# A change to a kernel

A Trainium2 kernel in raw Bass. Each change is traced through the code before it is run; then its result is given, and at the end why.

## The inputs

From the reference program:

~~~python
D_MODEL = 1024
BATCH = 1
SEQ = 256
DEPTH = 1
CTX_LEN = 256
GRID_W = 64
D_MIX = D_MODEL
RW_WIDTH = D_MIX // 2
RW_HEAD = 64
RW_HEADS = RW_WIDTH // RW_HEAD
DECAY_LORA = 64
AAA_LORA = 64
MLA_WIDTH = D_MIX - RW_WIDTH
MLA_HEADS = 8
QK_NOPE = 64
QK_ROPE = 32
QK_DIM = QK_NOPE + QK_ROPE
V_HEAD = MLA_WIDTH // MLA_HEADS
Q_LORA = 384
KV_LORA = 256
AXIS_DIM = QK_ROPE // 2
ROPE_THETA = 10000.0
Q_BLOCK = 128
NORM_EPS = 1e-6
LNX_EPS = 64e-5
ATTN_SCALE = QK_DIM ** -0.5
N_SHIFT = 3 * RW_WIDTH + 2 * DECAY_LORA + 2 * AAA_LORA
MLA_LAT = Q_LORA + KV_LORA + QK_ROPE
D_IN = N_SHIFT + RW_WIDTH + MLA_LAT + MLA_WIDTH
SPLITS = (N_SHIFT, N_SHIFT + RW_WIDTH, N_SHIFT + RW_WIDTH + MLA_LAT)
DEPTH_2 = 2
CHUNK = 64
SSM_WIDTH = D_MODEL // 4
SSM_GROUP = 16
SSM_GROUPS = SSM_WIDTH // SSM_GROUP
SSM_STATE = 64
GMLP_WIDTH = D_MODEL // 4
GMLP_HEADS = 4
GMLP_HEAD_DIM = GMLP_WIDTH // GMLP_HEADS
GMLP_WINDOW = 128
DIFF_WIDTH = D_MODEL // 2
DIFF_HEADS = 4
CONV_WIDTH = 3
def setup_inputs(seed=0):
    out = dict(first_inputs(seed))
    for name, value in second_inputs(seed + 1).items():
        if name != "x":
            out[name + "_2"] = value
    return out
def setup_inputs(seed=0):
    import zlib
    import numpy as np
    out = dict(_drawn_inputs(seed))
    spreads = {}
    factors = {'rw_w2': 8.0,
     'rw_a0': 7.277,
     'rw_kk': 5.737,
     'rw_ka': 6.059,
     'rw_lnx_g': 4.962,
     'rw_lnx_b': 8.0,
     'mla_q_norm_g': 8.0,
     'mla_kv_norm_g': 8.0,
     'mla_w_uq': 2.908,
     'ssm_a_re_2': 64.0,
     'ssm_a_im_2': 29.216,
     'ssm_log_dt_2': 29.504,
     'ssm_b_re_2': 40.856,
     'ssm_b_im_2': 43.128,
     'ssm_c_re_2': 40.608,
     'ssm_c_im_2': 41.2,
     'ssm_b_glu_2': 43.393,
     'gmlp_v_g_2': 5.746,
     'gmlp_b_s_2': 5.228,
     'q_norm_g_2': 4.509,
     'k_norm_g_2': 4.938,
     'subln_g_2': 4.937,
     'ffn_norm_g_2': 3.231,
     'conv_b_2': 3.173}
    for name, (base, spread) in spreads.items():
        noise = np.random.default_rng([zlib.crc32(name.encode()), seed]).standard_normal(out[name].shape)
        drawn = base * np.exp(spread * noise) if base else spread * noise
        out[name] = jnp.asarray(drawn.astype(out[name].dtype))
    for name, factor in factors.items():
        out[name] = (out[name] * factor).astype(out[name].dtype)
    return out
~~~

## The kernel

This version passes the check below. Parts that the changes do not touch are left out, as marked.

~~~python
from contextlib import ExitStack
from itertools import count as count_from
import math
import numpy as np
import concourse.bass as bass
from concourse import mybir
ALU = mybir.AluOpType
ACT = mybir.ActivationFunctionType
F32 = mybir.dt.float32
U8 = mybir.dt.uint8
AX_X = mybir.AxisListType.X
MUL, ADD, SUB, MAX, POW = ALU.mult, ALU.add, ALU.subtract, ALU.max, ALU.pow
P = 128
D = 1024
SEQ = 256
KD = D // P
RW, HEAD, HEADS = 512, 64, 8
RB = RW // P
N_SHIFT = 3 * RW + 256
Q_LORA, KV_LORA, ROPE = 384, 256, 32
QK = 96
ATTN_SCALE = QK ** -0.5
LNX_EPS = 64e-5
EPS = 1e-6
DECAY = math.exp(-0.5)
DEPTH = 2
SSM, GROUPS, STATE = 256, 16, 64
ST = GROUPS * STATE // P
D_FF = 2816
FB = D_FF // P
PAIRS = 2
UP_TILES = FB // PAIRS
DOWN_K = 4
DOWN_TILES = -(-FB // DOWN_K)
RING_1, RING_2 = 3, 4
SLOT = KD * 512
TWO_PI = 2.0 * math.pi
TWO_PI_DOWN = 6.2831845
ROUND = 1.5 * 2.0 ** 23
PI_PARTS = (6.28125, 0.0019350051879882812, TWO_PI - 6.28125 - 0.0019350051879882812)
GELU_C = math.sqrt(2.0 / math.pi)
# ... lines 42 to 47 left out
    at = 0
# ... lines 49 to 52 left out
CONST = {}
at = 0
# ... lines 55 to 60 left out
N_CONST = at
def shape_constants():
    c = np.zeros((P, N_CONST), np.float32)
    i = np.arange(P)
    def put(name, a):
        c[:a.shape[0], CONST[name]:CONST[name] + a.shape[1]] = a
# ... lines 67 to 85 left out
    put("time", np.tile(np.arange(256, dtype=np.float32), (P, 1)))
# ... lines 87 to 95 left out
    late = np.zeros((1, 256), np.float32)
# ... lines 97 to 103 left out
    tiles = []
    def add(name, src, k, cols):
        s = src.rearrange("(k p) n -> p k n", p=P)
        half = (k + 1) // 2
        tiles.append((name, [((0, half * cols), (half, cols), s[:, 0:half, :]), ((half * cols, k * cols), (k - half, cols), s[:, half:k, :])]))
    def add_ada(n):
        add(("ada", n), w["ada_w"][0, :, 512 * n:512 * n + 512], KD, 512)
# ... lines 111 to 138 left out
PROJ = [[("w", 0, 0, 128, 512), ("a", 0, 128, 128, 512), ("g", 0, 256, 128, 256), ("g", 1, 384, 128, 256)],
# ... lines 140 to 145 left out
MU_BLOCK = {"r": 0, "k": 4, "v": 8, "w": 12, "a": 13}
SHIFTED = [(k, i) for tile in PROJ for k, i, *_ in tile if k in MU_BLOCK]
GATES = [(k, i) for tile in PROJ for k, i, *_ in tile if k in ("g", "gm")]
LATENTS = [(k, i) for tile in PROJ for k, i, *_ in tile if k in ("cq", "ckv", "kr")]
US = {key: n + 1 for n, key in enumerate(SHIFTED)}
ORDER = ((2, 3, 0, 1), (3, 2, 1, 0))
LEVELS = 6
SEMAPHORES = """angle_raw a_bar_sc act_T angle b_spread bk_ch bonus_in c0 c_masked c_silu c_tanh consts crow d_bias d_hat d_rstd d_var
 d_w decays derived dt_exp e_made g_tanh gelu_in gelu_tanh h0 hp_pads k_tok kk_rn kk_sq kkf lam_exp lam_sum
 levels lora lw_in m_bias m_prob mix_gmlp mix_rw mix_ssm mod_cols out_done p2_load pads params_1 params_2 q2
 q_tok qk_rot qk_rstd qk_var rotated rotated_used rstd_1 rstd_a rstd_f rstd_lat s_in s_out scanned sine ssq ssq_a
 ssq_f tables u_theta us var_1 var_a var_f vec_step vg_n vg_rstd vg_var weights_used x1 x_in xs xs_a y_cubic
 y_gelu y_hat y_rstd y_tanh y_var""".split()
def build(nc, w, consts, levels, out):
    tiles = weight_tiles(w)
# ... lines 161 to 170 left out
    with ExitStack() as ctx:
        def sb(name, shape, dt=F32):
            return ctx.enter_context(nc.sbuf_tensor(name, shape, dt))
# ... lines 174 to 180 left out
        small = sb("small", [P, 512])
        NW = 30600
        work = sb("work", [P, NW])
        def take_work(at, *shape):
            n = int(np.prod(shape))
            assert at + n <= NW, (at, n)
            v = work[:, at:at + n]
            if len(shape) > 1:
                names = "abcd"[:len(shape)]
                v = v.rearrange(f"p ({' '.join(names)}) -> p {' '.join(names)}", **{k: m for k, m in zip(names, shape)})
            return v
        def C(name, n=P, rows=P):
            return con[0:rows, CONST[name]:CONST[name] + n]
        def col(name, n=1, i=0):
            a = COLS_1[name] + i
            return prm[:, a:a + n]
        bank = [ctx.enter_context(nc.psum_tensor(f"bank{b}", [P, 512], F32)) for b in range(8)]
        S = {n: ctx.enter_context(nc.semaphore(n)) for n in SEMAPHORES}
        bank_full = [ctx.enter_context(nc.semaphore(f"bank_full{b}")) for b in range(8)]
        bank_free = [ctx.enter_context(nc.semaphore(f"bank_free{b}")) for b in range(8)]
        slot_full = [ctx.enter_context(nc.semaphore(f"slot_full{s}")) for s in range(RING_2)]
        turns = {"short": 0, "long": 0}
        place = {}
        def turn(key, pool="short"):
            first, n = (0, 6) if pool == "short" else (6, 2)
            b, use = first + turns[pool] % n, turns[pool] // n
            turns[pool] += 1
            assert key not in place, key
            place[key] = (b, use + 1)
            return bank_free[b], use
        def bank_of(key):
            return bank[place[key][0]]
        def filling(key):
            return bank_full[place[key][0]], 1
        def when_full(key):
            return bank_full[place[key][0]], place[key][1]
        def emptying(key):
            return bank_free[place[key][0]], 1
        def when_empty(key):
            return bank_free[place[key][0]], place[key][1]
        vec_steps = count_from(1)
        def slot(n):
            s = slot_of[n]
            return ring[:, s * SLOT:(s + 1) * SLOT] if s < RING_1 else work[:, NW - (RING_2 - s) * SLOT:NW - (RING_2 - s - 1) * SLOT]
# ... lines 225 to 266 left out
        QM, AK = take_work(A0 + 5120, 2, 8, P), take_work(A0 + 7168, 2, 8, P)
        RBm, RKm = take_work(A0 + 9216, 2, 8, P), take_work(A0 + 11264, 2, 8, P)
        NT = take_work(A0 + 13312, 2, 2, 4, P)
        TM, XM = take_work(A0 + 15360, 2, 4, P), take_work(A0 + 16384, 2, 4, P)
# ... lines 271 to 283 left out
        M0 = 2576
# ... lines 285 to 288 left out
        v2 = take_work(M0 + 5632, 2, 512)
# ... lines 290 to 294 left out
        G0 = M0 + 16640
        m1, m2, xr = take_work(G0, 512), take_work(G0 + 512, 512), take_work(G0 + 1024, 512)
        gs = take_work(G0 + 1536, 2, 512)
        pr1, pr2 = take_work(G0 + 2560, 2, 512), take_work(G0 + 3584, 2, 512)
        qT2, kT2 = xnT[:, 0:4, :], xnT[:, 4:8, :]
        H0 = G0 + 4608
        prob2, wT2 = take_work(H0, 2, 512), take_work(H0 + 1024, 2, 512)
        o2 = qkr[:, 0]
        junk2, bexp = take_work(H0, D), take_work(H0 + 1024, 2, 2, 4, 32)
        tabs = take_work(H0 + 1536, 2, 2, 2, 64)
        xs2 = take_work(G0 + 2048, 2, D)
        rot = take_work(G0 + 1536, 2, 8, 64)
        ang = take_work(G0, ST, SEQ)
# ... lines 308 to 312 left out
        def shift_dest(key):
            kind, i = key
            return {"w": usw, "a": usa}[kind] if kind in "wa" else {"k": kb, "v": vb, "r": rb}[kind][:, i, :]
# ... lines 316 to 318 left out
        def k2(l, name, n=1, i=0):
            base = (COLS_2A["all"] + COLS_2B["all"]) * l
            if name in COLS_2A:
                return prm2[:, base + COLS_2A[name] + i:base + COLS_2A[name] + i + n]
            base += COLS_2A["all"]
            return prm2[:, base + COLS_2B[name] + i:base + COLS_2B[name] + i + n]
# ... lines 325 to 327 left out
        def _(pe):
# ... lines 329 to 331 left out
            def weights(name, *shape):
                n = index[name]
                assert n == used[0], (name, n, used[0])
                used[0] += 1
                pe.wait_ge(slot_full[slot_of[n]], 32 * fills[n])
                v = slot(n)[:, 0:int(np.prod(shape))]
                return v.rearrange("p (k n) -> p k n", k=shape[0])
            def weights_done(key=None, ins=None):
                if ins is not None:
                    ins.then_inc(S["weights_used"], 1)
                    partly[0] += 1
                released.append((bank_full[place[key][0]], place[key][1]) if ins is None else (S["weights_used"], partly[0]))
# ... lines 344 to 346 left out
            b = bank_of("ccol")
            tr(b[:, 0:16], crow[0:16, :], ident[0:16, 0:16]).then_inc(*filling("ccol"))
            pe.wait_ge(*when_empty("ccol"))
            cc = small[:, 0:16].rearrange("p (j k) -> p k j", j=2)
            def modulation_rows(n):
                wt = weights(("ada", n), KD, 512)
                pe.wait_ge(*turn(("mod_row", n)))
                b = bank_of(("mod_row", n))
                for k in range(KD):
                    ins = mm(b[0:2, :], cc[:, k, :], wt[:, k, :], start=(k == 0), stop=(k == KD - 1))
                ins.then_inc(*filling(("mod_row", n)))
                weights_done(("mod_row", n))
            def modulation_columns(key, rows, ns):
                for n in ns:
                    pe.wait_ge(*when_empty(("mod_row", n)))
                pe.wait_ge(*turn(key))
                b = bank_of(key)
                for m in range(4 * len(ns)):
                    ins = tr(b[:, 2 * m:2 * m + 2], rows[0:2, P * m:P * m + P], ident[0:2, 0:2])
                ins.then_inc(*filling(key))
# ... lines 367 to 370 left out
            b = bank_of("prm")
            tr(b[:, 0:COLS_1["all"]], prow[0:COLS_1["all"], :], ident[0:COLS_1["all"], 0:COLS_1["all"]]).then_inc(*filling("prm"))
            pe.wait_ge(S["params_2"], 16 * 24)
            pe.wait_ge(*turn("prm2"))
# ... lines 375 to 479 left out
            N = 2 * HEADS
# ... lines 481 to 512 left out
            def decays_and_rates(i, d):
                c, n, lo = ORDER[d][i], 2 * i + d, 64 * d
                for key, wl, src in (("lw", 0, usw), ("la", 1, usa)):
                    pe.wait_ge(*turn((key, n)))
                    b = bank_of((key, n))
                    for k in range(RB):
                        ins = mm(b[:, P * k:P * k + P], lora[lo:lo + 64, wl, P * k:P * k + P], src[lo:lo + 64, P * c:P * c + P],
                                 start=True, stop=True)
                    ins.then_inc(*filling((key, n)))
# ... lines 522 to 539 left out
                    def gram(key, left, right):
                        pe.wait_ge(*turn(key))
                        b = bank_of(key)
                        lo = 64 * key[2]
                        for j in range(4):
                            ins = mm(b[:, P * j:P * j + P], left[lo:lo + 64, j, :], right[lo:lo + 64, j, :], start=True, stop=True)
                        ins.then_inc(*filling(key))
# ... lines 547 to 668 left out
            def project_out(l, name, tag):
                for j in range(2):
                    wt = weights((name, j) if l is None else (name, l, j), KD, 512)
                    for t in range(2):
                        pe.wait_ge(*turn((tag, l, j, t)))
                        b = bank_of((tag, l, j, t))
                        for k in range(KD):
                            ins = mm(b[:, :], mixT[:, k, P * t:P * t + P], wt[:, k, :], start=(k == 0), stop=(k == KD - 1))
                        ins.then_inc(*filling((tag, l, j, t)))
                    weights_done((tag, l, j, 1))
# ... lines 679 to 684 left out
            for l in range(DEPTH):
                def to_channels(key, norm):
                    pe.wait_ge(S["xs_a"], 2 * norm + 2)
                    for j in range(4):
                        pe.wait_ge(*turn((key, l, j)))
                        b = bank_of((key, l, j))
                        for i in range(2):
                            for t in range(2):
                                ins = tr(b[:, (2 * i + t) * P:(2 * i + t + 1) * P], xs2[:, t, P * (2 * j + i):P * (2 * j + i) + P], ident)
                        ins.then_inc(*filling((key, l, j)))
                    for j in range(4):
                        pe.wait_ge(*when_empty((key, l, j)))
# ... lines 697 to 705 left out
                def token_rows(n, cols, t):
                    if t == 0:
                        wt_now[0] = weights(("in2", l, n), KD, cols)
                    pe.wait_ge(*turn(("tok", l, n, t)))
                    b = bank_of(("tok", l, n, t))
                    for k in range(KD):
                        ins = mm(b[:, 0:cols], xnT[:, k, P * t:P * t + P], wt_now[0][:, k, :], start=(k == 0), stop=(k == KD - 1))
                    ins.then_inc(*filling(("tok", l, n, t)))
                    if t == 1:
                        weights_done(("tok", l, n, 1))
# ... lines 716 to 743 left out
                pe.wait_ge(*when_empty(("cT", l)))
                pe.wait_ge(*turn(("ssm_y", l), "long"))
                y = bank_of(("ssm_y", l))
                for s in range(ST + 2):
# ... lines 748 to 793 left out
                        ins.then_inc(*filling(("qkT", l, c, j)))
                for c in range(2):
                    for j in range(2):
                        pe.wait_ge(*when_empty(("qkT", l, c, j)))
                for t in range(2):
                    pe.wait_ge(*when_empty(("tok", l, 4, t)))
                for i in range(8 + 2):
                    if i < 8:
                        t, h = i // 4, i % 4
                        keys = P * (t + 1)
                        for c in range(2):
                            lo = 64 * c
                            pe.wait_ge(*turn(("ds", l, i, c)))
                            b = bank_of(("ds", l, i, c))
                            mm(b[:, 0:keys], qT2[lo:lo + 64, h, P * t:P * t + P], kT2[lo:lo + 64, h, 0:keys], start=True, stop=False)
                            ins = mm(b[:, keys - P:keys], C("late", 128, 1), C("late", 256, 1)[:, 128:256], start=False, stop=True)
                            ins.then_inc(*filling(("ds", l, i, c)))
                    if 1 <= i <= 8:
                        n = i - 1
                        pe.wait_ge(S["d_w"], 8 * l + n + 1)
                        pe.wait_ge(*turn(("dwT", l, n)))
                        b = bank_of(("dwT", l, n))
                        for k in range(n // 4 + 1):
                            ins = tr(b[:, P * k:P * k + P], prob2[:, n % 2, P * k:P * k + P], ident)
                        ins.then_inc(*filling(("dwT", l, n)))
                    if i >= 2:
                        n = i - 2
                        t, h = n // 4, n % 4
                        pe.wait_ge(*when_empty(("dwT", l, n)))
                        if h == 0:
                            pe.wait_ge(*turn(("do", l, t), "long"))
                            b_o = bank_of(("do", l, t))
                        for k in range(t + 1):
                            ins = mm(b_o[:, P * h:P * h + P], wT2[:, n % 2, P * k:P * k + P], v2[:, k, P * h:P * h + P], start=(k == 0), stop=(k == t))
                        if h == 3:
                            ins.then_inc(*filling(("do", l, t)))
                pe.wait_ge(S["d_hat"], 2 * (l + 1))
                for j in range(2):
                    pe.wait_ge(*turn(("doT", l, j)))
                    b = bank_of(("doT", l, j))
                    for i in range(2):
                        for t in range(2):
# ... lines 836 to 878 left out
        def _(act):
            A = nc.scalar
# ... lines 881 to 907 left out
            act.wait_ge(S["crow"], 32)
            A.activation(cth[0:16, :], crow[0:16, :], ACT.Tanh, scale=0.5).then_inc(S["c_tanh"], 1)
            act.wait_ge(S["x_in"], 32)
            for t in range(4):
                A.activation(junk, xc[:, t, :], ACT.Square, accum_out=small[:, 112 + t:113 + t]).then_inc(S["ssq"], 1)
                act.wait_ge(S["ssq"], t + 1)
            act.wait_ge(S["mod_cols"], 1)
# ... lines 915 to 978 left out
            N = 2 * HEADS
# ... lines 980 to 991 left out
            def tanh_rows(n):
                d = n % 2
                if n:
                    act.wait_ge(S["bk_ch"], n)
                for key, dst, c0 in (("lw", thw, 88), ("la", tha, 96)):
                    act.wait_ge(*when_full((key, n)))
                    b = bank_of((key, n))
                    for k in range(RB):
                        ins = A.activation(dst[:, k, :], b[:, P * k:P * k + P], ACT.Tanh, scale=0.5, bias=small[:, c0 + RB * d + k:c0 + RB * d + k + 1])
                    ins.then_inc(*emptying((key, n)))
            for i in range(4):
# ... lines 1003 to 1033 left out
                for d in range(2):
                    for g in range(2):
                        key = ("rhs", 2 * i + d, g)
                        act.wait_ge(*when_full(key))
                        b = bank_of(key)
                        A.activation(rhs_sb[:, d, SEQ * g:SEQ * g + SEQ], b[:, 0:SEQ], ACT.Copy).then_inc(*emptying(key))
            for j in range(2):
                act.wait_ge(*when_full(("yT", j)))
# ... lines 1042 to 1046 left out
            for j in range(2):
                act.wait_ge(*when_full(("gate_b", j)))
                b = bank_of(("gate_b", j))
                A.activation(gate_b[:, 512 * j:512 * j + 512], b[:, :], ACT.Copy).then_inc(*emptying(("gate_b", j)))
            act.wait_ge(S["x1"], 2)
            for t in range(2):
                A.activation(junk, xc[:, t, :], ACT.Square, accum_out=small[:, 240 + t:241 + t]).then_inc(S["ssq_f"], 1)
                act.wait_ge(S["ssq_f"], t + 1)
            def state_parameters(l):
                act.wait_ge(S["p2_load"], 16 * P2_DMAS * (l + 1))
                A.activation(small[:, 384:400], ldt_b, ACT.Exp).then_inc(S["dt_exp"], 1)
                act.wait_ge(S["u_theta"], l + 1)
                A.activation(small[:, 440:448], small[:, 432:440], ACT.Exp)
                A.activation(small[:, 464:480], small[:, 448:464], ACT.Sin, scale=TWO_PI_DOWN).then_inc(S["a_bar_sc"], 1)
            act.wait_ge(S["h0"], 2)
            for l in range(DEPTH):
                def square_sums(norm):
                    for t in range(2):
                        A.activation(junk2, xc[:, t, :], ACT.Square, accum_out=small[:, 256 + t:257 + t]).then_inc(S["ssq_a"], 1)
                        act.wait_ge(S["ssq_a"], 2 * norm + t + 1)
                def channels_even(key, gain):
                    for j in range(0, 4, 2):
                        act.wait_ge(*when_full((key, l, j)))
                        b = bank_of((key, l, j))
                        for i in range(2):
                            k = 2 * j + i
                            ins = A.activation(xnT[:, k, :], b[:, SEQ * i:SEQ * i + SEQ], ACT.Copy, scale=k2(l, gain, 1, k))
                        ins.then_inc(*emptying((key, l, j)))
# ... lines 1075 to 1081 left out
                for m in range(2):
                    act.wait_ge(*when_full(("u", l, m)))
                    b = bank_of(("u", l, m))
                    A.activation(uT[:, m, :], b[:, 0:SEQ], ACT.Copy).then_inc(*emptying(("u", l, m)))
                for m in range(2):
                    act.wait_ge(*when_full(("u", l, 2 + m)))
                    b = bank_of(("u", l, 2 + m))
                    A.activation(ug[:, m, :], b[:, 0:SEQ], ACT.Copy).then_inc(*emptying(("u", l, 2 + m)))
                for t in range(2):
                    key = ("tok", l, 1, t)
                    act.wait_ge(*when_full(key))
                    b = bank_of(key)
                    A.activation(vg[:, t, :], b[:, 0:SEQ], ACT.Copy).then_inc(*emptying(key))
                key = ("cT", l)
                act.wait_ge(*when_full(key))
                b = bank_of(key)
                A.activation(cT[:, 0].rearrange("p a b -> p (a b)"), b[:, 0:256], ACT.Copy)
                A.activation(cT[:, 1].rearrange("p a b -> p (a b)"), b[:, 0:256], ACT.Copy, scale=-1.0)
                A.activation(cT[:, 2].rearrange("p a b -> p (a b)"), b[:, 256:512], ACT.Copy, scale=-1.0).then_inc(*emptying(key))
                key = ("bT", l)
                act.wait_ge(*when_full(key))
                b = bank_of(key)
                A.activation(bT.rearrange("p a b c -> p (a b c)"), b[:, :], ACT.Copy).then_inc(*emptying(key))
                act.wait_ge(S["angle"], 2 * l + 1)
                A.activation(csc[:, :, 1, :], ang, ACT.Sin, scale=TWO_PI_DOWN).then_inc(S["sine"], 1)
                for c in range(2):
                    for t in range(2):
                        key = ("tok", l, 2 + c, t)
                        act.wait_ge(*when_full(key))
                        b = bank_of(key)
                        A.activation(qk[:, c, t, :], b[:, :], ACT.Copy).then_inc(*emptying(key))
                    if c == 0:
                        act.wait_ge(S["angle"], 2 * l + 2)
                        A.activation(csc[:, :, 0, :], ang, ACT.Sin, scale=TWO_PI_DOWN)
                        A.activation(csc[:, :, 2, :], ang, ACT.Sin, scale=TWO_PI_DOWN).then_inc(S["tables"], 1)
                for t in range(2):
                    key = ("tok", l, 4, t)
                    act.wait_ge(*when_full(key))
                    b = bank_of(key)
                    A.activation(v2[:, t, :], b[:, :], ACT.Copy).then_inc(*emptying(key))
                act.wait_ge(S["y_cubic"], l + 1)
                A.activation(m2, m2, ACT.Tanh, scale=GELU_C).then_inc(S["y_tanh"], 1)
                act.wait_ge(S["derived"], l + 1)
                act.wait_ge(*when_full(("glu", l)))
# ... lines 1126 to 1129 left out
                for c in range(2):
                    for j in range(2):
                        key = ("qkT", l, c, j)
                        act.wait_ge(*when_full(key))
                        b = bank_of(key)
                        A.activation((qT2, kT2)[c][:, 2 * j:2 * j + 2, :].rearrange("p a b -> p (a b)"), b[:, :], ACT.Copy).then_inc(*emptying(key))
                act.wait_ge(S["lam_sum"], l + 1)
                A.activation(small[:, 362:364], small[:, 360:362], ACT.Exp).then_inc(S["lam_exp"], 1)
                act.wait_ge(S["derived"], l + 1)
                for i in range(8 + 1):
                    if i < 8:
                        keys = P * (i // 4 + 1)
                        act.wait_ge(S["d_bias"], 8 * l + i + 1)
                        for c in range(2):
                            q = 2 * (i % 2) + c
                            act.wait_ge(*when_full(("ds", l, i, c)))
                            b = bank_of(("ds", l, i, c))
                            A.activation(prob2[:, i % 2, SEQ * c:SEQ * c + keys], b[:, 0:keys], ACT.Exp,
                                               bias=small[:, 332 + q:333 + q], scale=0.125, accum_out=small[:, 336 + q:337 + q]).then_inc(*emptying(("ds", l, i, c)))
                    if i >= 1:
                        key = ("dwT", l, i - 1)
                        keys = P * ((i - 1) // 4 + 1)
                        act.wait_ge(*when_full(key))
                        b = bank_of(key)
                        A.activation(wT2[:, (i - 1) % 2, 0:keys], b[:, 0:keys], ACT.Copy).then_inc(*emptying(key))
                for j in range(2):
                    act.wait_ge(*when_full(("doT", l, j)))
                    b = bank_of(("doT", l, j))
                    A.activation(mixT[:, 4 + 2 * j:6 + 2 * j, :].rearrange("p a b -> p (a b)"), b[:, :], ACT.Copy, scale=small[:, 366:367]).then_inc(*emptying(("doT", l, j)))
                for t in range(2):
                    act.wait_ge(*when_empty(("out2", l, 1, t)))
# ... lines 1161 to 1163 left out
                def gelu_part(m):
                    act.wait_ge(S["gelu_in"], FB * l + m + 1)
                    A.activation(ge[:, m % 2, 1, :], ge[:, m % 2, 0, :], ACT.Tanh, scale=GELU_C).then_inc(S["gelu_tanh"], 1)
                for m in range(FB):
                    act.wait_ge(*when_full(("up", l, m)))
# ... lines 1169 to 1180 left out
        def _(vec):
            V = nc.vector
            TS, TT, STT, TC = V.tensor_scalar, V.tensor_tensor, V.scalar_tensor_tensor, V.tensor_copy
            def per(v, n, count):
                return v.rearrange("p (c o) -> p c o", o=1).to_broadcast([P, count, n])
            def rep(v, count):
                return v.rearrange("p (o n) -> p o n", o=1).to_broadcast([P, count, v.shape[1]])
            vec.wait_ge(S["c_tanh"], 1)
            STT(out=crow[0:16, :], in0=cth[0:16, :], scalar=1.0, in1=crow[0:16, :], op0=ADD, op1=MUL).then_inc(S["c_silu"], 1)
            vec.wait_ge(*when_full("ccol"))
            b = bank_of("ccol")
            TS(small[:, 0:16], b[:, 0:16], 0.5, None, MUL).then_inc(*emptying("ccol"))
            def take_row(n, dst):
                vec.wait_ge(*when_full(("mod_row", n)))
                b = bank_of(("mod_row", n))
                TC(dst, b[0:2, :]).then_inc(*emptying(("mod_row", n)))
# ... lines 1197 to 1228 left out
            vec.wait_ge(*when_empty("mod"))
            STT(out=small[:, 16:24], in0=small[:, 16:24], scalar=1.0, in1=col("norm_g", 8), op0=ADD, op1=MUL).then_inc(S["vec_step"], 1)
            vec.wait_ge(S["vec_step"], next(vec_steps))
            ins = STT(out=small[:, 24:32], in0=small[:, 24:32], scalar=1.0, in1=col("norm_g", 8), op0=ADD, op1=MUL)
# ... lines 1233 to 1242 left out
            for blocks in PROJ:
                for kind, i, off, rows_, toks in blocks:
                    key = (kind, i)
                    if kind in MU_BLOCK:
# ... lines 1247 to 1249 left out
                        u = ubuf[:, shifted % 2, 0:segs, :]
                        STT(out=dst, in0=u[:, :, 0:SEQ], scalar=col("mu_prev", 1, m), in1=dst, op0=MUL, op1=ADD).then_inc(S["vec_step"], 1)
                        vec.wait_ge(S["vec_step"], next(vec_steps))
                        STT(out=dst, in0=u[:, :, 2:SEQ + 2], scalar=col("mu_next", 1, m), in1=dst, op0=MUL, op1=ADD).then_inc(S["us"], 1)
                        shifted += 1
                        if kind == "k":
# ... lines 1256 to 1315 left out
            N = 2 * HEADS
            def take_o(k):
                vec.wait_ge(*when_full(("o", k)))
                b = bank_of(("o", k))
                STT(out=mixT[:, 4 + k, :], in0=b[:, 0:SEQ], scalar=0.5, in1=gm[:, k, :], op0=MUL, op1=MUL).then_inc(*emptying(("o", k)))
# ... lines 1321 to 1325 left out
                    V.tensor_reduce(small[:, 164 + q:165 + q], b[:, :], AX_X, MAX, negate=True).then_inc(S["vec_step"], 1)
# ... lines 1327 to 1345 left out
            def gram(dst, key, mask):
                vec.wait_ge(*when_full(key))
                b = bank_of(key)
                TT(dst, b[:, :].rearrange("p (a b) -> p a b", a=4), rep(C(mask), 4), MUL).then_inc(*emptying(key))
            def log_decays(n):
                vec.wait_ge(*when_empty(("la", n)))
                TS(thw, thw, -0.5 * DECAY, -0.5 * DECAY, MUL, ADD).then_inc(S["vec_step"], 1)
                vec.wait_ge(S["vec_step"], next(vec_steps))
                for k in range(RB):
                    ins = V.tensor_tensor_scan(LL[:, k, :], C("ones"), thw[:, k, :], 0.0, MUL, ADD)
                ins.then_inc(S["vec_step"], 1)
                vec.wait_ge(S["vec_step"], next(vec_steps))
            def center(n):
                d = n % 2
                dec = small[:, 132 + 8 * d:140 + 8 * d]
                TC(dec[:, 0:4], LL[:, :, 63]).then_inc(S["vec_step"], 1)
                vec.wait_ge(S["vec_step"], next(vec_steps))
                TT(dec[:, 4:8], LL[:, :, 127], dec[:, 0:4], SUB).then_inc(S["vec_step"], 1)
                vec.wait_ge(S["vec_step"], next(vec_steps))
                TT(LL, LL, per(dec[:, 0:4], P, 4), SUB).then_inc(S["vec_step"], 1)
                vec.wait_ge(S["vec_step"], next(vec_steps))
                TT(thw, LL, thw, SUB).then_inc(S["decays"], 1)
# ... lines 1368 to 1470 left out
                V.tensor_reduce(mean, y3, AX_X, ADD).then_inc(S["vec_step"], 1)
# ... lines 1472 to 1478 left out
                V.tensor_reduce(var, q3, AX_X, ADD).then_inc(S["vec_step"], 1)
# ... lines 1480 to 1523 left out
                def sc(a, n=8):
                    return small[:, a:a + n]
# ... lines 1526 to 1603 left out
            for l in range(DEPTH):
                def norm(n):
                    vec.wait_ge(S["ssq_a"], 2 * n + 2)
                    TS(small[:, 256:258], small[:, 256:258], 1.0 / D, EPS, MUL, ADD).then_inc(S["var_a"], 1)
                    vec.wait_ge(S["rstd_a"], n + 1)
                    for t in range(2):
                        TS(xs2[:, t, :], xc[:, t, :], small[:, 258 + t:259 + t], None, MUL).then_inc(S["xs_a"], 1)
                def channels_odd(key, gain):
                    for j in range(1, 4, 2):
                        vec.wait_ge(*when_full((key, l, j)))
                        b = bank_of((key, l, j))
                        for i in range(2):
                            k = 2 * j + i
                            ins = TS(xnT[:, k, :], b[:, SEQ * i:SEQ * i + SEQ], k2(l, gain, 1, k), None, MUL)
                        ins.then_inc(*emptying((key, l, j)))
# ... lines 1619 to 1654 left out
                vec.wait_ge(S["vec_step"], next(vec_steps))
                V.tensor_reduce(small[:, 360:362], lam_b[:, 0:2, :], AX_X, ADD).then_inc(S["lam_sum"], 1)
                TS(small[:, 366:367], k2(l, "sub_g"), 1.0 - lam_init, None, MUL).then_inc(S["vec_step"], 1)
                vec.wait_ge(S["vec_step"], next(vec_steps))
# ... lines 1659 to 1690 left out
                for t in range(2):
                    STT(out=vtmp[:, 0:SEQ], in0=vg[:, t, :], scalar=1.0, in1=vg[:, t, :], op0=MUL, op1=MUL, accum_out=small[:, 260 + t:261 + t]).then_inc(S["vec_step"], 1)
                    vec.wait_ge(S["vec_step"], next(vec_steps))
                TS(small[:, 260:262], small[:, 260:262], 1.0 / SEQ, EPS, MUL, ADD).then_inc(S["vg_var"], 1)
# ... lines 1695 to 1697 left out
                for c in range(2):
                    vec.wait_ge(*when_empty(("tok", l, 2 + c, 1)))
                    for t in range(2):
                        TT(vtmp, qk[:, c, t, :], qk[:, c, t, :], MUL).then_inc(S["vec_step"], 1)
                        vec.wait_ge(S["vec_step"], next(vec_steps))
                        a = 264 + 16 * c + 8 * t
                        V.tensor_reduce(small[:, a:a + 8], vtmp.rearrange("p (h n) -> p h n", h=8), AX_X, ADD).then_inc(S["vec_step"], 1)
                        vec.wait_ge(S["vec_step"], next(vec_steps))
                TS(small[:, 264:296], small[:, 264:296], 1.0 / 64, EPS, MUL, ADD).then_inc(S["qk_var"], 1)
                vec.wait_ge(S["y_tanh"], l + 1)
                STT(out=m2, in0=m2, scalar=1.0, in1=m1, op0=ADD, op1=MUL).then_inc(S["vec_step"], 1)
                vec.wait_ge(S["vec_step"], next(vec_steps))
                TS(mixT[:, 0:2, :].rearrange("p a b -> p (a b)"), m2, 0.5, None, MUL).then_inc(S["y_gelu"], 1)
# ... lines 1711 to 1726 left out
                vec.wait_ge(S["y_gelu"], l + 1)
                STT(out=m1, in0=m1, scalar=1.0, in1=mixT[:, 0:2, :].rearrange("p a b -> p (a b)"), op0=ADD, op1=MUL).then_inc(S["vec_step"], 1)
                vec.wait_ge(S["vec_step"], next(vec_steps))
                TS(mixT[:, 0:2, :].rearrange("p a b -> p (a b)"), m1, 0.5, None, MUL).then_inc(S["mix_ssm"], 1)
# ... lines 1731 to 1745 left out
                def attention_out(t):
                    key = ("do", l, t)
                    vec.wait_ge(*when_full(key))
                    b = bank_of(key)
                    o = o2[:, t, :].rearrange("p (h n) -> p h n", h=4)
                    TC(o2[:, t, :], b[:, :]).then_inc(*emptying(key))
                    vec.wait_ge(*when_empty(key))
                    TT(rot[:, 0].rearrange("p a b -> p (a b)"), o2[:, t, :], o2[:, t, :], MUL).then_inc(S["vec_step"], 1)
                    vec.wait_ge(S["vec_step"], next(vec_steps))
                    a = 344 + 4 * t
                    V.tensor_reduce(small[:, a:a + 4], rot[:, 0].rearrange("p a b -> p (a b)").rearrange("p (h n) -> p h n", h=4), AX_X, ADD).then_inc(S["vec_step"], 1)
                    vec.wait_ge(S["vec_step"], next(vec_steps))
                    TS(small[:, a:a + 4], small[:, a:a + 4], 1.0 / 128, EPS, MUL, ADD).then_inc(S["d_var"], 1)
                    vec.wait_ge(S["d_rstd"], 2 * l + t + 1)
                    TT(o, o, per(small[:, 352 + 4 * t:356 + 4 * t], 128, 4), MUL).then_inc(S["d_hat"], 1)
                for i in range(8 + 1):
                    if i < 8:
                        keys, q = P * (i // 4 + 1), 2 * (i % 2)
                        for c in range(2):
                            vec.wait_ge(*when_full(("ds", l, i, c)))
                            b = bank_of(("ds", l, i, c))
                            V.tensor_reduce(small[:, 328 + q + c:329 + q + c], b[:, 0:keys], AX_X, MAX, negate=True).then_inc(S["vec_step"], 1)
                            vec.wait_ge(S["vec_step"], next(vec_steps))
                        TS(small[:, 332 + q:334 + q], small[:, 328 + q:330 + q], 0.125, None, MUL).then_inc(S["d_bias"], 1)
                    if i >= 1:
                        n = i - 1
                        keys, q = P * (n // 4 + 1), 2 * (n % 2)
                        vec.wait_ge(*when_empty(("ds", l, n, 0)))
                        vec.wait_ge(*when_empty(("ds", l, n, 1)))
                        V.reciprocal(small[:, 340 + q:342 + q], small[:, 336 + q:338 + q]).then_inc(S["vec_step"], 1)
                        vec.wait_ge(S["vec_step"], next(vec_steps))
                        TT(small[:, 341 + q:342 + q], small[:, 341 + q:342 + q], small[:, 364:365], MUL).then_inc(S["vec_step"], 1)
                        vec.wait_ge(S["vec_step"], next(vec_steps))
                        p0, p1 = prob2[:, n % 2, 0:keys], prob2[:, n % 2, SEQ:SEQ + keys]
                        TS(p1, p1, small[:, 341 + q:342 + q], None, MUL).then_inc(S["vec_step"], 1)
                        vec.wait_ge(S["vec_step"], next(vec_steps))
                        STT(out=p0, in0=p0, scalar=small[:, 340 + q:341 + q], in1=p1, op0=MUL, op1=ADD).then_inc(S["d_w"], 1)
                attention_out(0)
                attention_out(1)
                for j in range(2):
                    for t in range(2):
                        vec.wait_ge(*when_full(("out2", l, j, t)))
                        b = bank_of(("out2", l, j, t))
# ... lines 1789 to 1793 left out
                def gate_part(m):
                    vec.wait_ge(S["gelu_tanh"], FB * l + m + 1)
                    p = m % 2
                    STT(out=ge[:, p, 1, :], in0=ge[:, p, 1, :], scalar=1.0, in1=cv[:, p, 0, :], op0=ADD, op1=MUL).then_inc(S["vec_step"], 1)
                    vec.wait_ge(S["vec_step"], next(vec_steps))
                    STT(out=actT[:, m, :], in0=ge[:, p, 1, :], scalar=0.5, in1=cv[:, p, 1, :], op0=MUL, op1=MUL).then_inc(S["act_T"], 1)
                for m in range(FB):
                    p = m % 2
# ... lines 1802 to 1826 left out
        def _(pool):
            G = nc.gpsimd
            def rsqrt(out_, in_):
                rows, n = in_.shape
                return G.tensor_tensor(out_, in_, C("negpow", 1, rows).to_broadcast([rows, n]), POW)
# ... lines 1832 to 1848 left out
            for l in range(DEPTH):
# ... lines 1850 to 1852 left out
                G.tensor_tensor(ang, small[:, 448:456].rearrange("p (c o) -> p c o", o=1).to_broadcast([P, ST, SEQ]),
                                     C("time", SEQ).rearrange("p (o n) -> p o n", o=1).to_broadcast([P, ST, SEQ]), MUL).then_inc(S["angle_raw"], 1)
                for s in range(ST):
                    pool.wait_ge(S["scanned"], ST * l + s + 1)
# ... lines 1857 to 1875 left out
                def go(dst, src):
                    sp.dma_start(dst, src).then_inc(S["p2_load"], 16)
                    count[0] += 1
                def spread(src, rows, n):
                    return src.rearrange("(o n) -> o n", o=1).to_broadcast([rows, n])
# ... lines 1881 to 1917 left out
NAMES = """x c ctx c_ctx ada_w ada_b norm_g w_in shift_mu rw_w0 rw_w2 rw_a0 rw_a2 rw_kk rw_ka rw_rk rw_lnx_g rw_lnx_b
# ... lines 1919 to 1921 left out
def kernel(**inputs):
    import concourse.bacc as bacc
    from concourse.bass_utils import run_bass_kernel_spmd
    nc = bacc.Bacc("TRN2", target_bir_lowering=False, num_devices=1)
    arrays = {n: np.ascontiguousarray(inputs[n]) for n in NAMES}
    floats, masks = shape_constants()
    arrays["constants"], arrays["level_masks"] = floats, masks
    aps = {n: nc.dram_tensor(f"in_{n}", a.shape, mybir.dt.from_np(a.dtype), kind="ExternalInput").ap() for n, a in arrays.items()}
    out = nc.dram_tensor("out_0", (1, SEQ, D), F32, kind="ExternalOutput").ap()
    build(nc, aps, aps["constants"], aps["level_masks"], out)
    r = run_bass_kernel_spmd(nc, [{f"in_{n}": a for n, a in arrays.items()}], core_ids=[0])
    return r.results[0]["out_0"]
~~~

## The check

Each version is built for the chip and then run in the instruction-level simulator with its race detector on. The run must end, and the outputs must be finite and agree with the reference within bounds. A version can fail by a data race, a semaphore race, a deadlock, NaN or inf, wrong values, a read of memory that it has not written, or a refusal by the build. The simulator fills memory that was never written with NaN and refuses most reads of bytes that still belong to an earlier tile.

## Change 1, to the kernel above

~~~diff
--- before.py
+++ after.py
@@ -149,6 +149,7 @@
 LATENTS = [(k, i) for tile in PROJ for k, i, *_ in tile if k in ("cq", "ckv", "kr")]
 US = {key: n + 1 for n, key in enumerate(SHIFTED)}
 ORDER = ((2, 3, 0, 1), (3, 2, 1, 0))
+SCORES = [((0, 1), 128), ((2, 3), 128)] + [((h,), 256) for h in range(4)]
 LEVELS = 6
 SEMAPHORES = """angle_raw a_bar_sc act_T angle b_spread bk_ch bonus_in c0 c_masked c_silu c_tanh consts crow d_bias d_hat d_rstd d_var
  d_w decays derived dt_exp e_made g_tanh gelu_in gelu_tanh h0 hp_pads k_tok kk_rn kk_sq kkf lam_exp lam_sum
@@ -298,7 +299,8 @@
         pr1, pr2 = take_work(G0 + 2560, 2, 512), take_work(G0 + 3584, 2, 512)
         qT2, kT2 = xnT[:, 0:4, :], xnT[:, 4:8, :]
         H0 = G0 + 4608
-        prob2, wT2 = take_work(H0, 2, 512), take_work(H0 + 1024, 2, 512)
+        probs = (take_work(M0 + 10496, 4, 2, P), take_work(M0 + 11520, 4, 2, SEQ))
+        wT2 = take_work(M0 + 13568, 3, 512)
         o2 = qkr[:, 0]
         junk2, bexp = take_work(H0, D), take_work(H0 + 1024, 2, 2, 4, 32)
         tabs = take_work(H0 + 1536, 2, 2, 2, 64)
@@ -797,36 +799,40 @@
                         pe.wait_ge(*when_empty(("qkT", l, c, j)))
                 for t in range(2):
                     pe.wait_ge(*when_empty(("tok", l, 4, t)))
-                for i in range(8 + 2):
-                    if i < 8:
-                        t, h = i // 4, i % 4
-                        keys = P * (t + 1)
+                for n in range(6):
+                    pe.wait_ge(*turn(("ds", l, n)))
+                    b = bank_of(("ds", l, n))
+                    heads, keys = SCORES[n]
+                    t = keys // P - 1
+                    for a, h in enumerate(heads):
                         for c in range(2):
-                            lo = 64 * c
-                            pe.wait_ge(*turn(("ds", l, i, c)))
-                            b = bank_of(("ds", l, i, c))
-                            mm(b[:, 0:keys], qT2[lo:lo + 64, h, P * t:P * t + P], kT2[lo:lo + 64, h, 0:keys], start=True, stop=False)
-                            ins = mm(b[:, keys - P:keys], C("late", 128, 1), C("late", 256, 1)[:, 128:256], start=False, stop=True)
-                            ins.then_inc(*filling(("ds", l, i, c)))
-                    if 1 <= i <= 8:
-                        n = i - 1
-                        pe.wait_ge(S["d_w"], 8 * l + n + 1)
-                        pe.wait_ge(*turn(("dwT", l, n)))
-                        b = bank_of(("dwT", l, n))
-                        for k in range(n // 4 + 1):
-                            ins = tr(b[:, P * k:P * k + P], prob2[:, n % 2, P * k:P * k + P], ident)
-                        ins.then_inc(*filling(("dwT", l, n)))
-                    if i >= 2:
-                        n = i - 2
-                        t, h = n // 4, n % 4
-                        pe.wait_ge(*when_empty(("dwT", l, n)))
-                        if h == 0:
-                            pe.wait_ge(*turn(("do", l, t), "long"))
-                            b_o = bank_of(("do", l, t))
-                        for k in range(t + 1):
-                            ins = mm(b_o[:, P * h:P * h + P], wT2[:, n % 2, P * k:P * k + P], v2[:, k, P * h:P * h + P], start=(k == 0), stop=(k == t))
-                        if h == 3:
-                            ins.then_inc(*filling(("do", l, t)))
+                            lo, o = 64 * c, (2 * a + c) * keys
+                            ins = mm(b[:, o:o + keys], qT2[lo:lo + 64, h, P * t:P * t + P], kT2[lo:lo + 64, h, 0:keys], start=True, stop=True)
+                    ins.then_inc(*filling(("ds", l, n)))
+                def weighted_values(n):
+                    pe.wait_ge(S["d_w"], 3 * l + n + 1)
+                    pe.wait_ge(*turn(("dwT", l, n)))
+                    b = bank_of(("dwT", l, n))
+                    t, heads = (0, range(4)) if n == 0 else (1, range(2 * n - 2, 2 * n))
+                    for q, (h, k) in enumerate((h, k) for h in heads for k in range(t + 1)):
+                        ins = tr(b[:, P * q:P * q + P], probs[t][:, h, 0, P * k:P * k + P], ident)
+                    ins.then_inc(*filling(("dwT", l, n)))
+                def gather_values(n):
+                    pe.wait_ge(*when_empty(("dwT", l, n)))
+                    t, heads = (0, range(4)) if n == 0 else (1, range(2 * n - 2, 2 * n))
+                    if n < 2:
+                        pe.wait_ge(*turn(("do", l, t), "long"))
+                    b = bank_of(("do", l, t))
+                    for q, (h, k) in enumerate((h, k) for h in heads for k in range(t + 1)):
+                        ins = mm(b[:, P * h:P * h + P], wT2[:, n, P * q:P * q + P], v2[:, k, P * h:P * h + P], start=(k == 0), stop=(k == t))
+                    if n != 1:
+                        ins.then_inc(*filling(("do", l, t)))
+                weighted_values(0)
+                weighted_values(1)
+                gather_values(0)
+                weighted_values(2)
+                gather_values(1)
+                gather_values(2)
                 pe.wait_ge(S["d_hat"], 2 * (l + 1))
                 for j in range(2):
                     pe.wait_ge(*turn(("doT", l, j)))
@@ -1136,22 +1142,28 @@
                 act.wait_ge(S["lam_sum"], l + 1)
                 A.activation(small[:, 362:364], small[:, 360:362], ACT.Exp).then_inc(S["lam_exp"], 1)
                 act.wait_ge(S["derived"], l + 1)
-                for i in range(8 + 1):
-                    if i < 8:
-                        keys = P * (i // 4 + 1)
-                        act.wait_ge(S["d_bias"], 8 * l + i + 1)
+                def score_weights(n):
+                    heads, keys = SCORES[n]
+                    act.wait_ge(S["d_bias"], 6 * l + n + 1)
+                    act.wait_ge(*when_full(("ds", l, n)))
+                    b = bank_of(("ds", l, n))
+                    for a, h in enumerate(heads):
                         for c in range(2):
-                            q = 2 * (i % 2) + c
-                            act.wait_ge(*when_full(("ds", l, i, c)))
-                            b = bank_of(("ds", l, i, c))
-                            A.activation(prob2[:, i % 2, SEQ * c:SEQ * c + keys], b[:, 0:keys], ACT.Exp,
-                                               bias=small[:, 332 + q:333 + q], scale=0.125, accum_out=small[:, 336 + q:337 + q]).then_inc(*emptying(("ds", l, i, c)))
-                    if i >= 1:
-                        key = ("dwT", l, i - 1)
-                        keys = P * ((i - 1) // 4 + 1)
-                        act.wait_ge(*when_full(key))
-                        b = bank_of(key)
-                        A.activation(wT2[:, (i - 1) % 2, 0:keys], b[:, 0:keys], ACT.Copy).then_inc(*emptying(key))
+                            q = 8 * (keys // P - 1) + 2 * h + c
+                            ins = A.activation(probs[keys // P - 1][:, h, c, :], b[:, (2 * a + c) * keys:(2 * a + c + 1) * keys], ACT.Exp,
+                                               bias=small[:, 16 + q:17 + q], scale=0.125, accum_out=small[:, 32 + q:33 + q])
+                    ins.then_inc(*emptying(("ds", l, n)))
+                def take_weights(n):
+                    key = ("dwT", l, n)
+                    act.wait_ge(*when_full(key))
+                    b = bank_of(key)
+                    A.activation(wT2[:, n, :], b[:, :], ACT.Copy).then_inc(*emptying(key))
+                for n in range(5):
+                    score_weights(n)
+                take_weights(0)
+                score_weights(5)
+                take_weights(1)
+                take_weights(2)
                 for j in range(2):
                     act.wait_ge(*when_full(("doT", l, j)))
                     b = bank_of(("doT", l, j))
@@ -1758,28 +1770,41 @@
                     TS(small[:, a:a + 4], small[:, a:a + 4], 1.0 / 128, EPS, MUL, ADD).then_inc(S["d_var"], 1)
                     vec.wait_ge(S["d_rstd"], 2 * l + t + 1)
                     TT(o, o, per(small[:, 352 + 4 * t:356 + 4 * t], 128, 4), MUL).then_inc(S["d_hat"], 1)
-                for i in range(8 + 1):
-                    if i < 8:
-                        keys, q = P * (i // 4 + 1), 2 * (i % 2)
-                        for c in range(2):
-                            vec.wait_ge(*when_full(("ds", l, i, c)))
-                            b = bank_of(("ds", l, i, c))
-                            V.tensor_reduce(small[:, 328 + q + c:329 + q + c], b[:, 0:keys], AX_X, MAX, negate=True).then_inc(S["vec_step"], 1)
-                            vec.wait_ge(S["vec_step"], next(vec_steps))
-                        TS(small[:, 332 + q:334 + q], small[:, 328 + q:330 + q], 0.125, None, MUL).then_inc(S["d_bias"], 1)
-                    if i >= 1:
-                        n = i - 1
-                        keys, q = P * (n // 4 + 1), 2 * (n % 2)
-                        vec.wait_ge(*when_empty(("ds", l, n, 0)))
-                        vec.wait_ge(*when_empty(("ds", l, n, 1)))
-                        V.reciprocal(small[:, 340 + q:342 + q], small[:, 336 + q:338 + q]).then_inc(S["vec_step"], 1)
-                        vec.wait_ge(S["vec_step"], next(vec_steps))
-                        TT(small[:, 341 + q:342 + q], small[:, 341 + q:342 + q], small[:, 364:365], MUL).then_inc(S["vec_step"], 1)
-                        vec.wait_ge(S["vec_step"], next(vec_steps))
-                        p0, p1 = prob2[:, n % 2, 0:keys], prob2[:, n % 2, SEQ:SEQ + keys]
-                        TS(p1, p1, small[:, 341 + q:342 + q], None, MUL).then_inc(S["vec_step"], 1)
-                        vec.wait_ge(S["vec_step"], next(vec_steps))
-                        STT(out=p0, in0=p0, scalar=small[:, 340 + q:341 + q], in1=p1, op0=MUL, op1=ADD).then_inc(S["d_w"], 1)
+                def score_max(n):
+                    heads, keys = SCORES[n]
+                    q, m = 8 * (keys // P - 1) + 2 * heads[0], 2 * len(heads)
+                    vec.wait_ge(*when_full(("ds", l, n)))
+                    s = bank_of(("ds", l, n))[:, :].rearrange("p (m k) -> p m k", m=m)
+                    TS(s[0:64, :, keys - 64:keys], C("ones", 64, 64).rearrange("p (o k) -> p o k", o=1).to_broadcast([64, m, 64]), -1e30, None, MUL).then_inc(S["vec_step"], 1)
+                    vec.wait_ge(S["vec_step"], next(vec_steps))
+                    V.tensor_reduce(small[:, q:q + m], s, AX_X, MAX, negate=True).then_inc(S["vec_step"], 1)
+                    vec.wait_ge(S["vec_step"], next(vec_steps))
+                    TS(small[:, 16 + q:16 + q + m], small[:, q:q + m], 0.125, None, MUL).then_inc(S["d_bias"], 1)
+                def combine(t, n, heads):
+                    for d in (n, n + 1):
+                        vec.wait_ge(*when_empty(("ds", l, d)))
+                    q, m = 8 * t + 2 * heads[0], 2 * len(heads)
+                    V.reciprocal(small[:, 48 + q:48 + q + m], small[:, 32 + q:32 + q + m]).then_inc(S["vec_step"], 1)
+                    vec.wait_ge(S["vec_step"], next(vec_steps))
+                    odd = small[:, 48 + q:48 + q + m].rearrange("p (h c) -> p h c", c=2)[:, :, 1]
+                    TS(odd, odd, small[:, 364:365], None, MUL).then_inc(S["vec_step"], 1)
+                    vec.wait_ge(S["vec_step"], next(vec_steps))
+                    for h in heads:
+                        p1 = probs[t][:, h, 1, :]
+                        ins = TS(p1, p1, small[:, 49 + 8 * t + 2 * h:50 + 8 * t + 2 * h], None, MUL)
+                    ins.then_inc(S["vec_step"], 1)
+                    vec.wait_ge(S["vec_step"], next(vec_steps))
+                    for h in heads:
+                        p0, p1 = probs[t][:, h, 0, :], probs[t][:, h, 1, :]
+                        ins = STT(out=p0, in0=p0, scalar=small[:, 48 + 8 * t + 2 * h:49 + 8 * t + 2 * h], in1=p1, op0=MUL, op1=ADD)
+                    ins.then_inc(S["d_w"], 1)
+                for n in range(4):
+                    score_max(n)
+                combine(0, 0, (0, 1, 2, 3))
+                score_max(4)
+                score_max(5)
+                combine(1, 2, (0, 1))
+                combine(1, 4, (2, 3))
                 attention_out(0)
                 attention_out(1)
                 for j in range(2):
~~~

### Trace

1. The hunks, in order.
- `SCORES` lists six score banks per layer: two with 128 keys and two heads each, four with 256 keys and one head each.
- `prob2` goes. `probs` is [4,2,128] at M0+10496 and [4,2,256] at M0+11520. `wT2` is [3,512] at M0+13568.
- PE: `ds` keys shrink from 16 to 6 per layer, `dwT` from 8 to 3. The `late` matmuls go. `do` keeps two long banks.
- ACT: `score_weights` and `take_weights`, with bias in small 16..31 and sums in small 32..47.
- DVE: `score_max` writes a mask into PSUM, with maxima in small 0..15. `combine` uses small 48..63. `d_bias` counts 6 per layer and `d_w` 3.

2. Do the score segments fit one bank? For n=0, `o = (2*a+c)*128` gives 0, 128, 256, 384, ending at 512. For n=2, keys=256 gives o=0 and 256, ending at 512. Every column is written. Each matmul has start and stop both True, so no partial sum is open when a later start clears the bank's bits; PSUM clears bits, not data. That part is sound.

3. c=0 contracts partitions 0..63 and c=1 partitions 64..127, and both now write one bank. The Trainium skill (PSUM) warns that two TensorE writes from different row tiles of one tiling mode into one bank and quadrant can collide. The old code gave each c its own bank, though for c=1 its `late` matmul at partition 0 followed a matmul at partition 64 in the same bank, with a different row count. Within the program the two writes name disjoint columns, on one engine, whose matmuls start and complete in program order by the TensorE page. There is therefore no overlapping-byte race, but a real bank hazard on silicon remains. Whether the simulator's detector reports it is not shown by any printed line. This stays open as the main risk.

4. Is the mask legal and equal to the old one? `s[0:64, :, keys-64:keys]` is [64,4,64] for n=0 and [64,2,64] for n=2. `C("ones", 64, 64)` broadcasts to the same shape. The output is fp32 PSUM with one SBUF input, legal for VectorE. `ones` is the multiplier of a running sum in `log_decays`, so it holds ones on 128 partitions and 128 columns. The result is -1e30 on the last 64 keys for the first 64 queries. The values of `late` sit in lines 97 to 103, left out. The old matmul covered the last 128 keys as a rank-one product, and `CHUNK = 64` agrees with the half-block form. Overwriting rather than adding gives zero weight either way after Exp.

5. Ordering in a score bank: PE's single `filling` is on the last matmul. DVE waits `when_full`, masks, waits `vec_step`, reduces, waits `vec_step`, scales and increments `d_bias`. ACT waits `d_bias` 6l+n+1 before reading. So PE, DVE and ACT take turns on the bank. Each key is filled once and emptied once, matching `turn`.

6. Columns of small: n=1 has heads (2,3), q=4, m=4, so maxima go to 4..7 and bias to 20..23. ACT's h=2, c=0 gives q=4 and bias 20. n=5 has h=3, q=14: maxima 14..15, bias 30..31, sums 46..47. `combine(1,4,(2,3))` has q=12, m=4: reciprocals of 44..47 into 60..63. The odd ones, 61 and 63, are multiplied by small 364. The TS scalar is 49+8+4=61 for h=2, and the STT scalar is 60. All match.

7. Were small 0..63 live? Columns 0..15 feed `modulation_rows`, and 16..31 hold first-block scales. Both serve the first block; the gate rows come before `x1`, and the layer loop begins after that. Printed loop code uses 256 and up. Some users are left out (state_parameters among them), so this closes only for the printed lines.

8. Heads against waits. `combine(0,0,...)` waits ds 0 and 1, the four heads at t=0. `combine(1,2,(0,1))` waits ds 2 and 3. `combine(1,4,(2,3))` waits ds 4 and 5. ACT's increment is on the last Exp of each key; the PSUM page calls that queue strict FIFO. Inside `combine`, a `vec_step` wait separates reciprocal, odd scaling, p1 scaling and the STT. The STTs increment `d_w` on the last one, and the VectorE queue is FIFO too.

9. Can the orders deadlock? In layer 0, DVE runs score_max 0..3 and PE fills all six banks without needing dwT. ACT runs 0..3. DVE's combine 0 needs ds 0 and 1 empty: met. Then d_bias reaches 5 and 6, ACT does score 4, and `take_weights(0)` needs dwT 0, which needs d_w=1 and a bank freed by ds 0: met. ACT's score 5 follows. `combine(1,2)` makes d_w=2, so PE transposes n=1, then gathers 0 after `take_weights(0)`. `combine(1,4)` needs ds 5, which ACT performs before `take_weights(1)`, so d_w=3 is reached and n=2 follows. In layer 1 the counts are 7..12 and 4..6, met the same way. No cycle.

10. Transposes and gathers. n=0 enumerates (0,0)..(3,0) into four blocks. n=1 enumerates (0,0),(0,1),(1,0),(1,1), and n=2 does heads 2 and 3. ACT copies all 512 columns to `wT2[:, n]`, and the gather enumerates identically. `do` at t=1 takes its turn at n=1 and is filled once at n=2. Each h group finishes before the next start=True, so finished data survives.

11. What occupied M0+10496..15104? The view definitions are partly in lines left out, 290 to 294 among them. One inference from printed shapes: `csc` is [8,3,256], 6144 floats, and 16640-6144=10496, so this looks like `csc`. ACT writes `csc` before the ssm work. PE's `ssm_y` work precedes every `ds` fill in PE's queue, and ACT's first Exp waits on `ds` full and on `d_bias`, behind DVE's own ssm work. Pool's per-`s` results appear to feed PE, though those lines are not printed. The new regions end at M0+15104, below G0=M0+16640, so gs, rot and `ang` are untouched; `v2` ends at M0+6656.

12. Later reuse: DVE's `attention_out(1)` waits for `do` t=1, after PE's last read of `probs` and `wT2`. Next-layer `csc` writes by ACT come after PE's next `bT` fill, later in PE's queue. A pool write such as the `hp_pads` one is unseen, so nothing printed convicts it.

13. Weighing: counts, columns, shapes and queue orders agree on every printed path. The open items are the two row tiles sharing a bank, and unseen lifetimes in the reused region. The riskiest new access is ACT's Exp into `probs` over the likely `csc` bytes, closed by `act.wait_ge(*when_full(("ds", l, n)))` behind PE's ssm work. The forecast is a pass, with a bank conflict or race as the likeliest way to be wrong.

Verdict before the run: it passes the check (chance of passing: 69 in 100).

### Result

The version failed with a data race.

~~~text
PsumBankConflict: PSUM bank conflict (core 0): PE WRITE(bank0) and the earlier PE WRITE(bank0) both use PSUM bank 0, partitions 0-31, and nothing orders them: the earlier instruction is PE instruction #2705 and engine PE is only synchronized with PE instructions through #2704. PSUM collision: two Tensor Engine matmuls from different row tiles (stationary operands at SBUF partitions 0 and 64, tiling mode 64x128) write the same PSUM bank quadrant (partitions 0-127 and 0-127) without ordering. The PE array runs different row tiles of one tiling mode concurrently; on trn2 this is NRT error 1004 (PSUM_COLLISION) at 4 or more fp32 columns per matmul and silently wrong sums at 1-2 columns.
Prior Instruction I-3848 :  PE Matmult wait:S[bank_free0]>=94 out=[dt.float32@bank0_set:[[512, 128], [1, 128]]] in=[dt.float32@work_set+3600:[[30600, 64], [1, 128]], dt.float32@work_set+2576:[[30600, 64], [1, 128]]] start_tensor_calc=True stop_tensor_calc=True tile_size=(64, 128) tile_position=(0, 0) 
Current Instruction I-3849 :  PE Matmult out=[dt.float32@bank0_set+128:[[512, 128], [1, 128]]] in=[dt.float32@work_set+1962000:[[30600, 64], [1, 128]], dt.float32@work_set+1960976:[[30600, 64], [1, 128]]] start_tensor_calc=True stop_tensor_calc=True tile_size=(64, 128) tile_position=(64, 0) 
~~~

## Trying a fix

Step 3 found this fault: I-3848 and I-3849 are its c=0 and c=1 matmuls at n=0, h=0, row tiles 0 and 64, columns 0 and 128 of bank0, and queue order does not separate them. PE needs a completion wait between the halves.

~~~diff
--- before.py
+++ after.py
@@ -156,5 +156,5 @@
  levels lora lw_in m_bias m_prob mix_gmlp mix_rw mix_ssm mod_cols out_done p2_load pads params_1 params_2 q2
  q_tok qk_rot qk_rstd qk_var rotated rotated_used rstd_1 rstd_a rstd_f rstd_lat s_in s_out scanned sine ssq ssq_a
- ssq_f tables u_theta us var_1 var_a var_f vec_step vg_n vg_rstd vg_var weights_used x1 x_in xs xs_a y_cubic
+ score_half ssq_f tables u_theta us var_1 var_a var_f vec_step vg_n vg_rstd vg_var weights_used x1 x_in xs xs_a y_cubic
  y_gelu y_hat y_rstd y_tanh y_var""".split()
 def build(nc, w, consts, levels, out):
@@ -805,8 +805,11 @@
                     heads, keys = SCORES[n]
                     t = keys // P - 1
-                    for a, h in enumerate(heads):
-                        for c in range(2):
+                    for c in range(2):
+                        for a, h in enumerate(heads):
                             lo, o = 64 * c, (2 * a + c) * keys
                             ins = mm(b[:, o:o + keys], qT2[lo:lo + 64, h, P * t:P * t + P], kT2[lo:lo + 64, h, 0:keys], start=True, stop=True)
+                        if c == 0:
+                            ins.then_inc(S["score_half"], 1)
+                            pe.wait_ge(S["score_half"], 6 * l + n + 1)
                     ins.then_inc(*filling(("ds", l, n)))
                 def weighted_values(n):
~~~

All c=0 matmuls of a bank now complete before its first c=1 matmul starts, and each half stays in one row tile. The new semaphore rises six times per layer, so 6l+n+1 reaches 12 with PE waiting only on its own earlier work. Column offsets stay, so readers are unaffected. The risk left is a fault hidden behind the first: likely a left-out user of the reused work region or of small 0 to 63, or the mask. Chance of passing: 80 in 100.

The patched version passed the check.

The run confirms that the wait on `score_half` orders the two row tiles in each score bank and that no second fault showed; the patched version was not run on a chip. It cures the fault, and the batching stays. The overlap of the c=0 and c=1 matmuls within a bank, which it takes away, is the fault itself. The bank choice is the other place: a bank for each `c`, as before the change, needs no such wait.

## Why change 1 failed

The Trainium skill's PSUM page decides it: row tiles of one tiling mode may not write one bank and quadrant at the same time, and software must order them. For matmuls of this width the page measured error 1004 on a chip; this kernel was not run on one. Before the change, `turn(("ds", l, i, c))` gave each half its own bank.

The trace in hindsight. Step 3 reached the right pair and the right rule. It then set against them that there is "no overlapping-byte race" and that matmuls "start and complete in program order". Neither answers the rule: it concerns bank and quadrant rather than bytes, and the PSUM page makes software order row tiles despite the single queue.

The step left open whether the detector reports the hazard, and step 13 turned that open item into a pass. The printed `lo = 64 * c`, a `b` set outside the `c` loop, full 128-partition outputs and no wait between the matmuls were enough to forecast a failure by a race.

Step 2's "That part is sound" holds for columns and written bits alone. Step 5's "take turns on the bank" holds between engines but misses PE against itself. The counts in steps 6, 8 and 9 stand when recounted, and the patched version passed with them unchanged.

To carry over. When matmuls of one tiling mode that run in different row tiles, such as partitions 0 to 63 and 64 to 127, write one PSUM bank and the same 32-partition quadrant of it, check that a completion wait or an explicit drain stands between the row tiles; otherwise give each row tile its own bank or its own quadrants. Disjoint columns and the order of the TensorE queue do not make a bank and quadrant shared by such row tiles safe.
